# A change to a kernel

A Trainium2 kernel in raw Bass. Each change is traced through the code before it is run; then its result is given, and at the end why.

## The inputs

From the reference program:

~~~python
D_MODEL = 1024
BATCH = 1
SEQ = 512
DEPTH = 2
DEC_BATCH = 8
DEC_SEQ = 1
PAST_LEN = 512
PAGE_SIZE = 128
DEPTH_A = DEPTH // 2
DEPTH_B = DEPTH - DEPTH_A
A_HEAD = 64
A_HEADS = D_MODEL // A_HEAD
LORA_DECAY = 64
LORA_AAA = 64
LORA_MV = 32
LORA_GATE = 160
LNX_EPS = 64e-5
WINDOWS = (128, 512, 2048)
DILATIONS = (1, 4, 16)
N_GROUPS_B = len(WINDOWS)
B_HEAD = 64
B_HEADS_PER_GROUP = D_MODEL // B_HEAD
B_KV_HEADS = 4
B_REP = B_HEADS_PER_GROUP // B_KV_HEADS
QBLOCK = 128
N_BUCKETS = 32
MAX_DISTANCE = 2048
MOE_GROUPS = 4
MOE_EXPERTS_PER_GROUP = 4
MOE_EXPERTS = MOE_GROUPS * MOE_EXPERTS_PER_GROUP
MOE_TOP_K = 2
MOE_HIDDEN = 512
ALPHA = (2.0 * DEPTH) ** 0.25
BETA = (8.0 * DEPTH) ** -0.25
LN_EPS = 1e-5
kernel_name = 'yoco_rwkv7_dilated_hmoe_step'
~~~

## The kernel

This version passes the check below. Parts that the changes do not touch are left out, as marked.

~~~python
import math
from contextlib import ExitStack
import numpy as np
import concourse.bass as bass
from concourse import mybir
F32 = mybir.dt.float32
I32 = mybir.dt.int32
U32 = mybir.dt.uint32
ACT = mybir.ActivationFunctionType
ALU = mybir.AluOpType
AX = mybir.AxisListType.X
D = 1024
SEQ = 512
REQ = 8
ROWS = SEQ + REQ
TILES = 5
KT = D // 128
HALF = ROWS // 2
HEADS = 16
HD = 64
PAIRS = HEADS // 2
CHUNK = 64
CHUNKS = SEQ // CHUNK
EXPERTS = 16
# ... lines 25 to 29 left out
KVH = 4
REP = 4
NEG = -1.0e30
DECAY = -math.exp(-0.5)
RING = 6
SBUF_TOP = 229344
QUERY_SLOTS = (2, 3)
OTHER_SLOTS = (0, 1, 4, 5)
EXTRA = 8
SLOT = 2048
CAP = 96
SUBS = CAP // 32
# ... lines 42 to 45 left out
def tile_rows(t):
    return 128 if t < 4 else REQ
RKV_END = 12
TIME_OUT_END = RKV_END + 4
MOE0_END = TIME_OUT_END + 6 * EXPERTS
KV_END = MOE0_END + 6
ATT_OUT_END = KV_END + 16
MOE1_END = ATT_OUT_END + 6 * EXPERTS
# ... lines 54 to 59 left out
    def __init__(self):
        self.at, self.parts, self.n = {}, [], 0
    def add(self, name, a):
        full = np.zeros((128, a.shape[1]), np.float32)
        full[:a.shape[0]] = a
        self.at[name] = (self.n, a.shape[1])
        self.parts.append(full)
        self.n += a.shape[1]
# ... lines 68 to 84 left out
    own = [(0, True)] * 3
# ... lines 86 to 114 left out
    c.add("valid", np.stack([(np.arange(128) < tile_rows(t)) for t in range(TILES)], 1).astype(np.float32))
# ... lines 116 to 123 left out
class Core:
    def __init__(self, nc, stack, io):
        self.nc, self.io, self.stack = nc, io, stack
        self.names = 0
        self.layout = constants()
        self.banks = [stack.enter_context(nc.psum_tensor(f"bank{i}", [128, 512], F32)) for i in range(8)]
        self.const = self.sb(stack, "const", [128, self.layout.n])
        self.ring = self.sb(stack, "ring", [128, RING, SLOT])
        self.phase = []
        self.slots = [self.ring[:, i] for i in range(RING)]
        self.landed = [nc.alloc_semaphore(f"weights_landed{i}") for i in range(RING + EXTRA)]
        self.slot_free = nc.alloc_semaphore("weight_slot_free")
        self.router = self.sb(stack, "router", [128, 2, KT, 32])
        self.router_bias = self.sb(stack, "router_bias", [128, 2, 20])
        self.router_landed = nc.alloc_semaphore("router_landed")
        self.table = self.dram("rows", [ROWS, D])
        self.tokens = self.dram("tokens", [ROWS, D])
        self.tokens_stored = nc.alloc_semaphore("tokens_stored")
        self.lists = self.dram("lists", [PLACES, 1], I32)
        self.ids = self.sb(stack, "ids", [128, TILES], I32)
        self.no_ids = self.sb(stack, "no_ids", [128, PLACES // 128], I32)
        self.expert_out = self.dram("expert_out", [PLACES, D])
        self.issued = 0
        self.landing = [0] * (RING + EXTRA)
        self.held_by = [-1] * (RING + EXTRA)
        self.slot_of = []
        self.lands_at = []
        self.used = 0
    def sem(self, name):
        self.names += 1
        self.phase.append(self.nc.alloc_semaphore(f"{name}_{self.names}"))
        return self.phase[-1]
# ... lines 156 to 159 left out
    def sb(self, stack, name, shape, dt=F32):
        self.names += 1
        return stack.enter_context(self.nc.sbuf_tensor(f"{name}_{self.names}", shape, dt))
# ... lines 163 to 165 left out
    def c(self, name, rows=128):
        at, n = self.layout.at[name]
        return self.const[0:rows, at:at + n]
    def att(self, table, name, rows=128):
        layout, tile = table
        at, n = layout.at[name]
# ... lines 172 to 193 left out
def columns(w, at, n=256):
# ... lines 195 to 198 left out
    def __init__(self, core, chunks):
        self.core, self.chunks = core, chunks
    def oldest_when(self, issued, pool, n, ahead=()):
        held = list(self.core.held_by)
        at = self.core.issued
# ... lines 204 to 211 left out
        core = self.core
# ... lines 213 to 215 left out
def time_mix_projections(core, vecs, out, kk, feed, low_dram):
    nc, ps, io = core.nc, core.banks, core.io
    with ExitStack() as own:
# ... lines 219 to 224 left out
        place = {"r": 0, "w": 1, "a": 4, "g": 5, "k": 2, "v": 3}
        order = ("r", "w", "a", "g", "k", "v")
        room = flat(out["v"])
        w1 = room[:, 0:512].rearrange("p (k n) -> p k n", k=KT)
        a1 = room[:, 512:1024].rearrange("p (k n) -> p k n", k=KT)
        second, low = room[:, 1040:1040 + D], room[:, 2064:2064 + ROWS]
# ... lines 231 to 235 left out
        S = core.sem
        ident_in, x_in, shift_in, vectors_in = S("ident_landed"), [S(f"x_landed{t}") for t in range(TILES)], S("shift_landed"), S("vectors_landed")
        const_in, small_in = S("const_landed"), S("lowrank_weights_landed")
        turned, kept_lo, kept_hi, vec_turned, vec_kept, sh_turned = (
            S("x_turned"), S("x_copied_low"), S("x_copied_high"), S("vectors_turned"), S("vectors_copied"), S("shift_turned"))
# ... lines 241 to 244 left out
        kk_made, squared, summed, capped, logged, rooted = (
            S("kk_scaled"), S("kk_squared"), S("kk_summed"), S("kk_capped"), S("kk_logged"), S("kk_rooted"))
        decayed, gained, k_made, kk_done = S("decay_summed"), S("k_gain"), S("k_made"), S("kk_normed")
        LOW, GATE, WAK, VALUES = 8, 10, 12, 36
        core.used_at_block = core.used
# ... lines 250 to 522 left out
def time_mix_chunks(core, f, kk):
    nc, ps, io = core.nc, core.banks, core.io
    QUADS = PAIRS // 2
    with ExitStack() as own:
# ... lines 527 to 537 left out
        tiles = lambda name, n, view: [view(core.sb(own, f"{name}{i}", [128, 512])[:, :]) for i in range(n)]
        N, Tt, V, VS = tiles("N", 2, by_head), tiles("Tt", 2, by_quad), tiles("V", 3, by_quad), tiles("VS", 2, by_pair)
        T, M, WT = tiles("T", 1, by_pair)[0], tiles("M", 1, by_pair)[0], tiles("WT", 1, by_pair)[0]
        W, U = tiles("W", 1, by_quad)[0], tiles("U", 1, by_head)[0]
        X = core.sb(own, "X", [128, 2, QUADS, 32])[:, :, :, :]
# ... lines 543 to 562 left out
        S = core.sem
# ... lines 564 to 574 left out
        st_stored, step, step_pool, y_stored = S("state_piece_stored"), S("step"), S("step_pool"), S("step_y_stored")
        rows = (slice(0, 64), slice(64, 128))
        ident = core.c("ident")
        over = lambda name, shape: core.c(name).rearrange("p (o t) -> p o t", o=1).to_broadcast([128] + shape)
        over2 = lambda name: core.c(name).rearrange("p (o u t) -> p o u t", o=1, u=1).to_broadcast([128, QUADS, 2, CHUNK])
        at = lambda c: slice(c * CHUNK, (c + 1) * CHUNK)
# ... lines 581 to 785 left out
                def add(k, l):
                    dve.wait_ge(d_ready, 5 * k + l)
                    for hp in range(2):
                        t = blocks(Tt[k % 2][:, :, hp], l, 1)
                        dve.tensor_tensor(t, t, packed(piece(hp, 256, 32), l), ALU.subtract).then_inc(tt_new, 1)
# ... lines 791 to 993 left out
        done = core.sem("state_turned")
        copied, stored = core.sem("state_copied"), core.sem("state_stored")
        back, turned = core.sem("step_y_landed"), core.sem("step_y_turned")
# ... lines 997 to 1022 left out
    nc, ps, io = core.nc, core.banks, core.io
# ... lines 1024 to 1028 left out
        S = core.sem
        low_in, rows_in = S("gate_weights_landed"), S("rows_landed")
        scaled, product = S("r_scaled"), S("rk_product")
        centred, summed, varied, gated = S("centred"), S("bonus_summed"), S("variance"), S("gate_product")
        squared, logged, rooted = S("squared"), S("logged"), S("rooted")
        bonus, part, done = S("bonus"), S("norm_part"), S("gated")
        gate_pair = lambda kt: 1 if kt >= 4 and kt % 2 else 3
        core.used_at_block = core.used
# ... lines 1037 to 1153 left out
def request_products(pe, bank, x, w, at=0):
# ... lines 1155 to 1159 left out
def keep_busy(core, pe, bank, n):
    for _ in range(n):
        pe.matmul(bank[:, :], core.c("ident"), core.const[:, 0:512], start=True, stop=True)
def run_together(core, *stages):
    with core.nc.Block() as block:
# ... lines 1165 to 1180 left out
        @block.gpsimd
        def _(pool):
# ... lines 1183 to 1189 stand in the diff
    gain, shift = core.sb(own, "gain", [128, D]), core.sb(own, "shift", [128, D])
    stats, mv = core.sb(own, "stats", [128, TILES, 4, 6]), core.sb(own, "mv", [128, TILES, 4])
    shift_rows, shift_part, base = core.sb(own, "shift_rows", [KT, 128]), core.sb(own, "shift_part", [128, 20]), core.sb(own, "logit_base", [128, 20])
    spread = core.sb(own, "shift_spread", [128, KT, 20])
    S = core.sem
# ... lines 1195 to 1201 stand in the diff
    used_at_block = core.used
    def sync(sp):
        core.used_at_block = used_at_block
        feed.upto(sp, 0, stop, early_slots)
        for i, t in enumerate(order):
            sp.wait_ge(final, 2 * i + 2)
            sp.dma_start(core.tokens[128 * t:128 * t + tile_rows(t), :], final_rows[0:tile_rows(t), t, :]).then_inc(core.tokens_stored, 16)
        feed.upto(sp, 4, stop, early_slots)
        core.used_at_block = used_at_block + 4
    def tensor(pe):
        def turn(i):
# ... lines 1213 to 1216 left out
            for kt in range(KT):
# ... lines 1218 to 1221 left out
                if kt % 4 == 3:
                    ins.then_inc(turned, 1)
        def logits(i):
# ... lines 1225 to 1233 stand in the diff
        w = [as_k(256)(core.take_chunk(pe)) for _ in range(4)]
        for q in range(4):
            request_products(pe, ps[4 + q // 2], z, w[q], 256 * (q % 2)).then_inc(req, 1)
        for t in range(4):
            for q in range(4):
                if t:
                    pe.wait_ge(added, 4 * (t - 1) + q + 1)
# ... lines 1241 to 1251 stand in the diff
                    logits(t)
                for kt in range(KT):
                    ins = pe.matmul(ps[q][:, 0:256], z[:, kt, t * 128:(t + 1) * 128], w[q][:, kt, :],
                                    start=kt == 0, stop=kt == KT - 1)
# ... lines 1256 to 1263 stand in the diff
        def add_requests():
            for h in range(2):
                dve.wait_ge(req, 2 * h + 2)
                r = rows[0:REQ, 4, half(h)]
                dve.scalar_tensor_tensor(r, r, ALPHA, ps[4 + h][0:REQ, :], ALU.mult, ALU.add).then_inc(req_added, 1)
                for g in range(1, 4):
                    dve.wait_ge(req_added, 4 * h + g)
                    dve.tensor_tensor(r, r, ps[4 + h][32 * g:32 * g + REQ, :], ALU.add).then_inc(req_added, 1)
                dve.wait_ge(req_added, 4 * h + 4)
                dve.bn_stats(stats[0:REQ, 4, h, :], r).then_inc(st, 1)
        def add(t, q):
            dve.wait_ge(mm, 4 * t + q + 1)
            r = rows[:, t, quarter(q)]
            dve.scalar_tensor_tensor(r, r, ALPHA, ps[q][:, 0:256], ALU.mult, ALU.add).then_inc(added, 1)
            dve.wait_ge(added, 4 * t + q + 1)
            dve.bn_stats(stats[:, t, q, :], r).then_inc(st, 1)
# ... lines 1280 to 1294 left out
        def finish(i, h):
# ... lines 1296 to 1299 left out
            dve.wait_ge(turned, 2 * i + h + 1)
            dve.scalar_tensor_tensor(final_rows[0:n, t, half(h)], rows[0:n, t, half(h)], mv[0:n, t, 2:3], shift[0:n, half(h)],
                                     ALU.mult, ALU.add).then_inc(final, 1)
        def logits(i):
            t = order[i]
# ... lines 1305 to 1311 stand in the diff
        dve.wait_ge(sh_turned, 1)
        dve.tensor_tensor(spread[:, :, :], wr[:, :, 0:20], ps[7][:, 0:KT].rearrange("p (k o) -> p k o", o=1).to_broadcast([128, KT, 20]),
# ... lines 1314 to 1339 stand in the diff
            n = tile_rows(t)
            act.wait_ge(ag, 3 * i + 3)
            act.activation(mv[0:n, t, 2:3], mv[0:n, t, 3:4], ACT.Sqrt).then_inc(root, 1)
        def keep(i, h):
            t = order[i]
            n = tile_rows(t)
            act.wait_ge(turned, 2 * i + h + 1)
            src = ps[6 + h][:, :].rearrange("p (q t) -> p q t", q=4)[:, :, 0:n]
            act.activation(x[:, 4 * h:4 * h + 4, t * 128:t * 128 + n], src, ACT.Copy).then_inc(kept, 1)
        act.dma_start(shift_rows[:, :], io["ln_b"][layer, 0, :].rearrange("(k p) -> k p", p=128)).then_inc(sh, 16)
        act.dma_start(gain[:, :], io["ln_g"][layer, 0:1, :].to_broadcast([128, D])).then_inc(got, 16)
        act.dma_start(shift[:, :], io["ln_b"][layer, 0:1, :].to_broadcast([128, D])).then_inc(got, 16)
        roots(0)
        for t in range(4):
            keep(t, 0)
# ... lines 1355 to 1360 stand in the diff
    for r in range(2):
# ... lines 1362 to 1366 left out
def expert_chunks(io, layer):
# ... lines 1368 to 1377 left out
            chunks += [(lambda slot: slot.rearrange("p (k n) -> p k n", k=2), down[e - 1, :, 2 * j:2 * j + 2]) for j in range(2)]
# ... lines 1379 to 1385 stand in the diff
    sg = core.sb(own, "sg", [128, SUBS, 128])
    hid = core.sb(own, "hid", [128, SUBS, 128])
    hT = core.sb(own, "hT", [128, SUBS, 128])
    yo = [core.sb(own, f"yo{i}", [128, SUBS, 256]) for i in range(2)]
    v_y = core.sb(own, "spill_y", [128, 2, 256])
    plan = {"slots": core.sb(own, "slots", [128, 2, TILES], I32), "weights": core.sb(own, "weights", [128, 2, TILES]),
            "expert": core.sb(own, "expert", [128, SPILLS], I32), "spills": core.sb(own, "spills", [128, 1], I32)}
# ... lines 1393 to 1408 stand in the diff
    sf = core.sb(own, "sf", [128, 2, TILES])
# ... lines 1410 to 1416 stand in the diff
    order = (0, 4, 1, 2, 3) if kv else range(TILES)
    at_place = [order.index(t) for t in range(TILES)]
    d, ex, rk, scat = core.sem("route_dve"), core.sem("route_exp"), core.sem("ranks"), core.sem("ids_scattered")
    listed, lists_made, lists_landed, ids_made = core.sem("listed"), core.sem("first_lists_made"), core.sem("lists_landed"), core.sem("ids_made")
    xl, xt, xc = [core.sem(f"expert_rows_landed{i}") for i in range(2)], core.sem("x_turned"), core.sem("x_copied")
    gu, sd, gd, hd = core.sem("gate_up"), core.sem("sigmoid"), core.sem("gated"), core.sem("hidden")
    ht, hc = core.sem("hidden_turned"), core.sem("hidden_copied")
    yd, yc, ys = core.sem("down"), core.sem("down_copied"), [core.sem(f"down_stored{i}") for i in range(2)]
# ... lines 1425 to 1431 left out
    turned, kept = core.sem("rows_turned"), core.sem("turned_kept")
    req, req_added, mm, ev = core.sem("kv_request_product"), core.sem("kv_request_added"), core.sem("kv_product"), core.sem("kv_copied")
    k_turned, k_kept = core.sem("k_turned"), core.sem("k_copied")
    steps = {}
# ... lines 1436 to 1445 left out
    def vector(dve):
        def step(ins, name=None):
            ins.then_inc(d, 1)
            count["n"] += 1
            if name:
                steps[name] = count["n"]
# ... lines 1452 to 1507 stand in the diff
        dve.wait_ge(ex, 2)
        step(dve.tensor_reduce(s[:, :, 6:7], g[:, :, :, 1], AX, ALU.add))
# ... lines 1510 to 1512 left out
        step(dve.tensor_tensor(ge[:, :, :], core.c("spillno").rearrange("p (w e) -> p w e", e=16),
                               cnt[:, 2:3, :].to_broadcast([128, SPILLS, 16]), ALU.is_ge))
        step(dve.tensor_reduce(ef[:, :], ge[:, :, :], AX, ALU.add))
        step(dve.tensor_scalar(ef[:, :], ef[:, :], 15.0, None, ALU.min))
# ... lines 1517 to 1524 stand in the diff
        def gated(e, u):
            i = SUBS * e + u
# ... lines 1527 to 1529 left out
            if e:
                dve.wait_ge(ht, i - SUBS + 1)
            dve.tensor_tensor(hid[:, u], sg[:, u], ps[u][:, 128:256], ALU.mult).then_inc(hd, 1)
# ... lines 1533 to 1539 stand in the diff
            if e + 1 < EXPERTS:
                take(e + 1)
            gated(e, 2)
            take_hidden(e)
            if e == 3:
                dve.wait_ge(core.tokens_stored, 16 * TILES * (layer + 1))
# ... lines 1546 to 1608 left out
        def keep_keys(u, i):
            t = order[i]
            n = tile_rows(t)
            for h in range(2):
                dve.wait_ge(k_turned, 2 * u + h + 1)
                dst = kF[:, :, :, :].rearrange("p g a r -> p (g a) r")[:, 3 * h:3 * h + 3]
                src = ps[5 + h][:, 0:384].rearrange("p (j r) -> p j r", j=3)
# ... lines 1616 to 1624 left out
        if kv:
            kF, v0 = kv
# ... lines 1627 to 1639 left out
    def sync(sp):
# ... lines 1641 to 1649 left out
        with sp.Fori(0, SPILLS) as i:
            with sp.If(i < n):
                e = sp.value_load(plan["expert"][0:1, bass.ds(i, 1)], min_val=0, max_val=EXPERTS - 1)
                pick = lambda w: w[bass.ds(e, 1)].rearrange("o p k n -> (o p) k n")
# ... lines 1654 to 1664 left out
        for i in range(TILES + 1):
# ... lines 1666 to 1673 left out
            if kv and i:
                t = order[i - 1]
                sp.wait_ge(ev if t < 4 else req_added, 3 * (t + 1) if t < 4 else 12)
                for g in range(3):
# ... lines 1678 to 1684 left out
                    sp.dma_start(dst, keys_values[i - 1][0:tile_rows(t), g * 512:(g + 1) * 512]).then_inc(out, 16)
# ... lines 1686 to 1691 stand in the diff
        act.activation(s[:, :, 7:8], s[:, :, 5:6], ACT.Exp).then_inc(ex, 1)
        def sigmoid(e):
            for u in range(SUBS):
                i = SUBS * e + u
                act.wait_ge(gu, i + 1)
                if e:
                    act.wait_ge(hd, i - SUBS + 1)
# ... lines 1699 to 1754 left out
        def keep(i):
            t = order[i]
            n = tile_rows(t)
            for h in range(2):
                act.wait_ge(turned, 2 * i + h + 1)
                src = ps[5 + h][:, :].rearrange("p (q t) -> p q t", q=4)[:, :, 0:n]
                act.activation(x[:, 4 * h:4 * h + 4, t * 128:t * 128 + n], src, ACT.Copy).then_inc(kept, 1)
# ... lines 1762 to 1782 left out
        else:
            act.wait_ge(eps_set, 1)
# ... lines 1785 to 1808 stand in the diff
            i = SUBS * e + u
            if e:
                pe.wait_ge(hc, SUBS * e)
# ... lines 1812 to 1820 stand in the diff
                for u in range(SUBS):
                    for q in range(4):
                        ins = pe.matmul(ps[u][32 * q:32 * q + 32, 0:256], xT[:, kt, 32 * u:32 * u + 32], gate_up(w, kt % 2, q),
# ... lines 1824 to 1828 left out
                    if kt == KT - 1:
                        ins.then_inc(gu, 1)
        def down(e):
            w = [core.take_chunk(pe).rearrange("p (k n) -> p k n", k=2) for _ in range(2)]
# ... lines 1833 to 1838 stand in the diff
                    for r in range(4):
                        ins = pe.matmul(ps[3 + i % 2][32 * r:32 * r + 32, 0:256], hT[:, u, 32 * k:32 * k + 32],
                                        w[k // 2][:, k % 2, 256 * r:256 * r + 256], start=k == 0, stop=k == 3)
                    if u == SUBS - 1 and k == 1:
                        ins.then_inc(core.slot_free, 1)
# ... lines 1844 to 1850 stand in the diff
                if e + 1 < EXPERTS:
                    turn_x(e + 1)
# ... lines 1853 to 1963 left out
    def gpsimd(pool):
        def gather(e, ids):
# ... lines 1966 to 1974 stand in the diff
            for t in range(TILES):
                n = tile_rows(t)
                pool.indirect_dma_start(out=core.lists, out_offset=bass.IndirectOffsetOnAxis(ap=plan["slots"][0:n, k, t:t + 1], axis=0),
                                        in_=core.ids[0:n, t:t + 1], in_offset=None).then_inc(scat, 16)
        pool.wait_ge(scat, 16 * 2 * TILES)
        pool.dma_start(lists[0:CAP, :], core.lists[0:SPILL_AT, :].rearrange("(r e) o -> r (e o)", e=EXPERTS)).then_inc(lists_landed, 16)
# ... lines 1981 to 2004 left out
class BiasTables:
    def __init__(self, core, ac, rel):
        self.core, self.ac, self.rel = core, ac, rel
        self.parts = ((0, 384, 4), (384, 544, 1), (544, 704, 1))
        self.vecs = [core.dram(f"bias_copies{g}", [HEADS, 32, hi - lo + shift]) for g, (lo, hi, shift) in enumerate(self.parts)]
        self.stored = core.sem("bias_stored")
    def place(self, scope):
        self.near = self.core.sb(scope, "near", [128, KVH, 4, 256])
        self.far = self.core.sb(scope, "far", [128, KVH, 640])
        self.far_at = (0, 64, 192, 384)
        self.loads = 2 * 2 * (4 + 8)
# ... lines 2016 to 2026 left out
    def store(self, pool, kept):
        pool.wait_ge(kept, 3)
        for g, (lo, hi, _) in enumerate(self.parts):
            src = self.v[:, lo:hi].rearrange("h (o x) -> h o x", o=1).to_broadcast([HEADS, 32, hi - lo])
# ... lines 2031 to 2042 left out
def decode_and_prompt_attention(core, ac, qF, kF, v0, vcl, rel, bias, z, feed, rows):
    nc, ps, io = core.nc, core.banks, core.io
# ... lines 2045 to 2047 left out
    core.used_at_block = core.used
    by_row = lambda slot: slot.rearrange("p (r c) -> p r c", r=REQ)
    KT = core.slots[OTHER_SLOTS[0]].rearrange("p (j k) -> p j k", j=16)
# ... lines 2051 to 2054 left out
    got, one, made, bias_kept = core.sem("attention_constants_landed"), core.sem("one_row"), core.sem("bias_product"), core.sem("bias_kept")
    classes = core.sem("values_by_class_landed")
    with ExitStack() as own:
# ... lines 2058 to 2073 left out
        kt, kc, qb, sr = core.sem("keys_turned"), core.sem("keys_copied"), core.sem("masked_q"), core.sem("dec_scores")
        rs, rx, ri, rd, rt, rc = core.sem("dec_softened"), core.sem("dec_exp"), core.sem("dec_inverted"), core.sem("dec_probs"), core.sem("dec_turned"), core.sem("dec_turned_copied")
        ro, r2, rz, rk = core.sem("dec_out"), core.sem("dec_out_copied"), core.sem("dec_picked"), core.sem("dec_kept")
        landed = [core.sem(f"bias_landed{a}") for a in range(2)]
        sc, nr, sf, ex, iv, dv = core.sem("scores"), core.sem("near_added"), core.sem("softened"), core.sem("exps"), core.sem("inverted"), core.sem("probs")
        tu, pc, od, zc, back = core.sem("turned"), core.sem("turned_copied"), core.sem("out_ready"), core.sem("out_kept"), core.sem("rows_back")
        with nc.Block() as block:
# ... lines 2081 to 2311 left out
                def keep(p):
                    a, c, j = pairs[p]
                    dve.wait_ge(od, p + 1)
                    dst = z[:, 4 * a:4 * a + 4, c + 128 * j:c + 128 * j + 128:4].rearrange("p (s h) i -> p s i h", s=2)
                    dve.tensor_copy(dst, ps[6][:, 0:128].rearrange("p (s i h) -> p s i h", s=2, i=32)).then_inc(zc, 1)
# ... lines 2317 to 2371 left out
            def _(act):
# ... lines 2373 to 2382 left out
                for job in range(24):
# ... lines 2384 to 2387 left out
                    for h in range(2):
                        src = ps[2 * (job % 3) + h]
# ... lines 2390 to 2418 left out
def program(nc, io):
    with ExitStack() as st:
        core = Core(nc, st, io)
        vecs = core.sb(st, "vecs", [128, 104])
        low = nc.sbuf_base
# ... lines 2424 to 2432 left out
        feed = Feed(core, chunks)
        home = nc.alloc_sbuf_tensor_at("rows_home", [128, TILES, D], F32, offset=low + 4 * KT * ROWS)
        kF = nc.alloc_sbuf_tensor_at("kF", [128, 3, 2, ROWS], F32, offset=SBUF_TOP - 4 * (6 * ROWS + 1024))
        v0 = nc.alloc_sbuf_tensor_at("v0", [128, 4, 256], F32, offset=SBUF_TOP - 4 * 1024)
        early = nc.alloc_sbuf_tensor_at("x_early", [128, KT, ROWS], F32, offset=low)
        with ExitStack() as s1:
            f = {n: core.sb(s1, n, [128, KT, ROWS]) for n in "rkvaw"}
            with ExitStack() as s2:
# ... lines 2441 to 2446 left out
                rows = core.sb(s2, "rows", [128, TILES, D])
                time_mix_gate(core, vecs, f, kk, rows, feed, low_dram)
                rows_end = low + 4 * KT * ROWS + 4 * TILES * D
                dead = [rows_end + 4 * SLOT * i for i in range(3)] + [low + 5 * 4 * KT * ROWS + 4 * SLOT * i for i in range(2)]
                later = [low + 4 * 4 * KT * ROWS + 4 * SLOT * i for i in range(2)] + [low + 6 * 4 * KT * ROWS]
# ... lines 2452 to 2467 stand in the diff
            core.next_phase()
        rows = nc.alloc_sbuf_tensor_at("rows_again", [128, TILES, D], F32, offset=nc.sbuf_base)
        with ExitStack() as s1:
# ... lines 2471 to 2473 left out
            top = SBUF_TOP - 4 * SLOT * EXTRA
            core.add_slots(1, [top + 4 * SLOT * i for i in range(EXTRA)])
# ... lines 2476 to 2485 stand in the diff
_INS = ["x_prompt", "x_sample", "state_a_wkv", "state_a_shift", "cache_kv_g0", "cache_kv_g1", "cache_kv_g2",
# ... lines 2487 to 2505 left out
~~~

## The check

Each version is built for the chip and then run in the instruction-level simulator with its race detector on. The run must end, and the outputs must be finite and agree with the reference within bounds. A version can fail by a data race, a semaphore race, a deadlock, NaN or inf, wrong values, a read of memory that it has not written, or a refusal by the build. The simulator fills memory that was never written with NaN and refuses most reads of bytes that still belong to an earlier tile. The race detector takes semaphore waits and drains, with what follows from them, as order. Queue order serves between TensorE's matmuls and transposes, except in the row-tile case below; on another engine it does not order a compute instruction's write after an earlier compute instruction's read, whatever the distance. It also counts as data races, when nothing orders them, two engines on one PSUM bank and 32-partition quadrant, reads included; two matmuls from different row tiles of one tiling mode into one bank and quadrant; and two Pool instructions in which different Q7 cores both read or both write the same 16 partitions, the cores being counted from each operand's start partition. A wait on an engine's compute instruction covers its earlier compute instructions. Most reads of SBUF or PSUM bytes last written under another tensor's name are refused, padding included.

## Change 1, to the kernel above

~~~diff
--- before.py
+++ after.py
@@ -1183,7 +1183,67 @@
             for stage in stages:
                 if "gpsimd" in stage:
                     stage["gpsimd"](pool)
-def output_norm(core, own, z, rows, layer, feed, stop, final_rows, x, early_slots, L):
+class Routing:
+    def __init__(self, core, v_x, logits):
+        S = core.sem
+        self.logits = logits
+        self.picks = v_x[:, 0:2 * TILES * CAP].rearrange("p (u t c) -> p u t c", u=2, t=TILES)
+        self.cleared, self.done, self.selected = S("route_cleared"), S("route_step"), S("route_selected")
+        self.ranked, self.marked, self.picked = S("route_ranked"), S("route_marked"), S("route_picked")
+        self.steps = 0
+    def place(self, core, own, room):
+        by_tile = lambda a: a.rearrange("p (t e) -> p t e", t=TILES)
+        self.chosen, self.mine = core.sb(own, "chosen", [128, TILES, 16]), core.sb(own, "mine", [128, TILES, 16])
+        self.first, self.second = by_tile(room[:, 0:100]), by_tile(room[:, 100:200])
+        self.best, self.next = by_tile(room[:, 200:225]), by_tile(room[:, 225:250])
+        self.less, self.low, self.gap = room[:, 250:270], room[:, 270:275], by_tile(room[:, 275:295])
+    def clear(self, dve):
+        for a in (self.logits, self.chosen, self.mine, self.first, self.second, self.best, self.next):
+            dve.memset(a[:, 4, :], 0.0).then_inc(self.cleared, 1)
+        dve.wait_ge(self.cleared, 7)
+    def select(self, core, dve, i, t, n):
+        def step(ins):
+            self.steps += 1
+            ins.then_inc(self.done, 1)
+            dve.wait_ge(self.done, self.steps)
+        each = lambda a: a.rearrange("p (g e) -> p g e", e=4)
+        one = lambda a: a.rearrange("p (g o) -> p g o", o=1)
+        wide = lambda a: one(a).to_broadcast([n, 5, 4])
+        rank4 = core.c("rank16")[0:n, 0:4].rearrange("p (o e) -> p o e", o=1).to_broadcast([n, 5, 4])
+        scores, less, low = self.logits[0:n, t, :], self.less[0:n, :], self.low[0:n, :]
+        first, second = self.first[0:n, t, :], self.second[0:n, t, :]
+        for src, top, of in ((scores, self.best[0:n, t, :], first), (less, self.next[0:n, t, :], second)):
+            if of is second:
+                step(dve.scalar_tensor_tensor(less, first, 3.0 * NEG, scores, ALU.mult, ALU.add))
+            step(dve.tensor_reduce(one(top), each(src), AX, ALU.max))
+            step(dve.tensor_tensor(each(of), each(src), wide(top), ALU.is_equal))
+            step(dve.tensor_tensor(each(of), each(of), rank4, ALU.mult))
+            step(dve.tensor_reduce(one(low), each(of), AX, ALU.max))
+            step(dve.tensor_tensor(each(of), each(of), wide(low), ALU.is_equal))
+        chosen = self.chosen[0:n, t, :]
+        step(dve.tensor_tensor(chosen, first[:, 4:20], second[:, 4:20], ALU.add))
+        dve.tensor_tensor(each(chosen), each(chosen), one(first[:, 0:4]).to_broadcast([n, 4, 4]), ALU.mult).then_inc(self.selected, 1)
+    def rank(self, core, pe, i, order, bank):
+        for j in range(i):
+            pe.matmul(bank[:, 16 * i:16 * i + 16], core.c("ones"), self.chosen[:, order[j], :], start=j == 0, stop=False)
+        pe.wait_ge(self.selected, i + 1)
+        pe.matmul(bank[:, 16 * i:16 * i + 16], core.c("earlier"), self.chosen[:, order[i], :], start=i == 0, stop=True).then_inc(self.ranked, 1)
+    def pick(self, core, dve, i, t, n, bank):
+        dve.wait_ge(self.ranked, i + 1)
+        mine = self.mine[0:n, t, :]
+        dve.scalar_tensor_tensor(mine, bank[0:n, 16 * i:16 * i + 16], 1.0, self.chosen[0:n, t, :], ALU.add, ALU.mult).then_inc(self.marked, 1)
+        dve.wait_ge(self.marked, i + 1)
+        for e in range(2):
+            dve.tensor_tensor(self.picks[0:n, e, t, :], core.c("within")[0:n, :], mine[:, e:e + 1].to_broadcast([n, CAP]), ALU.is_equal).then_inc(self.picked, 1)
+    def gather(self, pe, i, t, n, rows, banks):
+        pe.wait_ge(self.picked, 2 * i + 1)
+        for kt in range(KT):
+            at = CAP * (kt % 4)
+            ins = pe.matmul(banks[kt // 4][:, at:at + CAP], rows[0:n, t, kt * 128:(kt + 1) * 128], self.picks[0:n, 0, t, :], start=i == 0, stop=i == 4)
+            if i == 4 and kt == 3:
+                ins.then_inc(self.gathered, 1)
+        return ins
+def output_norm(core, own, z, rows, layer, feed, stop, final_rows, x, early_slots, route):
     nc, ps, io = core.nc, core.banks, core.io
     order = (4, 0, 1, 2, 3)
     wr, br = core.router[:, layer], core.router_bias[:, layer]
@@ -1195,7 +1255,7 @@
     mm, added, req, req_added = S("out_product"), S("out_added"), S("request_product"), S("request_added")
     got, st, ag, root = S("norm_weights"), S("norm_stats"), S("norm_aggregated"), S("norm_root")
     scaled, final, turned, kept = S("norm_scaled"), S("norm_final"), S("rows_turned"), S("turned_kept")
-    sh_turned, kept_last = S("shift_turned"), S("last_turned_kept")
+    sh_turned, L = S("shift_turned"), route.logits
     sh, sp_made, sb_done, lg, lset = S("shift_landed"), S("shift_products"), S("shift_summed"), S("logits"), S("logits_set")
     half = lambda h: slice(512 * h, 512 * h + 512)
     quarter = lambda q: slice(256 * q, 256 * q + 256)
@@ -1225,9 +1285,7 @@
             t = order[i]
             n = tile_rows(t)
             for kt in range(KT):
-                if i == 4 and kt == 4:
-                    pe.wait_ge(kept_last, 1)
-                elif kt % 4 == 0:
+                if kt % 4 == 0:
                     pe.wait_ge(kept, 2 * i + kt // 4 + 1)
                 ins = pe.matmul(ps[4][0:n, 20 * t:20 * t + 20], x[:, kt, 128 * t:128 * t + n], wr[:, kt, 0:20], start=kt == 0, stop=kt == KT - 1)
             ins.then_inc(lg, 1)
@@ -1241,11 +1299,13 @@
                 if t == 0 and q == 1:
                     pe.wait_ge(sh, 16)
                     pe.transpose(ps[7][:, 0:KT], shift_rows[:, :], core.c("ident")[0:KT, 0:KT]).then_inc(sh_turned, 1)
-                if q == 2:
+                if q == (1 if t else 2):
                     if t == 0:
                         pe.wait_ge(sp_made, 1)
+                    else:
+                        route.rank(core, pe, t - 1, order, ps[5])
                     turn(t)
-                if q == 3:
+                if q == (2 if t else 3):
                     if t == 0:
                         pe.wait_ge(sp_made, 2)
                         pe.matmul(ps[5][:, 0:20], core.c("ones"), shift_part[:, :], start=True, stop=True).then_inc(sb_done, 1)
@@ -1256,8 +1316,9 @@
                 ins.then_inc(mm, 1)
             if t == 3:
                 pe.drain().then_inc(core.slot_free, 4)
-        pe.wait_ge(added, 13)
-        keep_busy(core, pe, ps[0], 3)
+        route.rank(core, pe, 3, order, ps[5])
+        pe.wait_ge(added, 14)
+        route.gather(pe, 0, 4, REQ, final_rows, ps)
         turn(4)
         logits(4)
     def vector(dve):
@@ -1305,7 +1366,13 @@
             n = tile_rows(t)
             dve.wait_ge(lg, i + 1)
             dve.scalar_tensor_tensor(L[0:n, t, :], ps[4][0:n, 20 * t:20 * t + 20], mv[0:n, t, 2:3], base[0:n, :], ALU.mult, ALU.add).then_inc(lset, 1)
-        dve.memset(L[:, 4, :], 0.0).then_inc(lset, 1)
+        def select(i):
+            logits(i)
+            dve.wait_ge(lset, i + 1)
+            route.select(core, dve, i, order[i], tile_rows(order[i]))
+        def pick(i):
+            route.pick(core, dve, i, order[i], tile_rows(order[i]), ps[5])
+        route.clear(dve)
         dve.wait_ge(core.router_landed, 16 * 8)
         add_requests()
         scale(0)
@@ -1314,26 +1381,27 @@
                           ALU.mult).then_inc(sp_made, 1)
         dve.wait_ge(sp_made, 1)
         dve.tensor_reduce(shift_part[:, :], spread[:, :, :].rearrange("p k c -> p c k"), AX, ALU.add).then_inc(sp_made, 1)
-        dve.wait_ge(lset, 1)
         for t in range(4):
             add(t, 0)
             add(t, 1)
             finish(t, 0)
             finish(t, 1)
-            add(t, 2)
-            if t == 0:
+            if t:
+                pick(t - 1)
+            else:
+                add(0, 2)
                 dve.wait_ge(sb_done, 1)
                 dve.tensor_tensor(base[:, :], ps[5][:, 0:20], br, ALU.add).then_inc(sp_made, 1)
                 dve.wait_ge(sp_made, 3)
-            logits(t)
+            select(t)
+            if t:
+                add(t, 2)
             add(t, 3)
             scale(t + 1)
+        pick(3)
         finish(4, 0)
-        dve.wait_ge(turned, 10)
-        dve.tensor_copy(x[:, 4:8, 3 * 128:4 * 128], ps[7][:, :].rearrange("p (q t) -> p q t", q=4)).then_inc(kept_last, 1)
         finish(4, 1)
-        logits(4)
-        dve.wait_ge(lset, 6)
+        select(4)
     def scalar(act):
         def roots(i):
             t = order[i]
@@ -1355,6 +1423,7 @@
             keep(t, 1)
             roots(t + 1)
         keep(4, 0)
+        keep(4, 1)
     return {"sync": sync, "tensor": tensor, "vector": vector, "scalar": scalar}
 def query_chunk(w, g, a, b):
     views, parts = [], []
@@ -1379,7 +1448,7 @@
     return chunks
 def gate_up(slot, i, q):
     return slot.rearrange("p (m k n) -> p m k n", m=2, k=2)[:, :, i, 128 * q:128 * q + 128]
-def expert_layer(core, own, v_x, L, ahead, rows, x, layer, stores, feed, stop, next_stop, kv=None):
+def expert_layer(core, own, v_x, route, ahead, rows, x, layer, stores, feed, stop, next_stop, final_rows, kv=None):
     nc, ps, io = core.nc, core.banks, core.io
     xe = [core.sb(own, f"xe{i}", [128, D]) for i in range(2)]
     xT = core.sb(own, "xT", [128, KT, CAP])
@@ -1393,16 +1462,13 @@
     every = range(RING + EXTRA)
     s = core.sb(own, "s", [128, TILES, 8])
     g = core.sb(own, "g", [128, TILES, 4, 2])
-    room = v_y[:, :, :].rearrange("p u k -> p (u k)")
-    best, second = room[:, 0:25], room[:, 25:50]
-    first_of, second_of, less = room[:, 50:150], room[:, 150:250], room[:, 250:350]
-    low, group, gap = room[:, 350:375], room[:, 375:395], room[:, 395:415]
+    route.place(core, own, v_y[:, :, :].rearrange("p u k -> p (u k)"))
+    route.gathered = core.sem("first_rows_gathered")
+    first_copied = core.sem("first_rows_copied")
+    gap = route.gap
     le = core.sb(own, "le", [128, 2, TILES, 16])
-    chosen = core.sb(own, "chosen", [128, TILES + 1, 16])
-    summed = core.sb(own, "summed", [128, 16 * (TILES + 1)])
-    at = summed[:, :].rearrange("p (e s) -> p s e", e=16)
-    mine = core.sb(own, "mine", [128, TILES, 16])
-    first = core.sb(own, "first_lists", [128, 2], I32)
+    mine = core.sb(own, "places", [128, TILES, 16])
+    first = core.sb(own, "first_list", [128, 1], I32)
     lists = core.sb(own, "lists", [128, EXPERTS], I32)
     v_list = core.sb(own, "spill_list", [128, 1], I32)
     cnt = core.sb(own, "cnt", [128, 5, 16])
@@ -1410,7 +1476,6 @@
     ef = core.sb(own, "ef", [128, SPILLS])
     over = hid[:, :, :].rearrange("p u k -> p (u k)")[:, 0:112].rearrange("p (e k) -> p e k", e=16)
     ge = hT[:, :, :].rearrange("p u k -> p (u k)")[:, 0:16 * SPILLS].rearrange("p (w e) -> p w e", e=16)
-    picks = v_x[:, 0:2 * TILES * CAP].rearrange("p (u t c) -> p u t c", u=2, t=TILES)
     stats, mv = core.sb(own, "stats", [128, TILES, 2, 6]), core.sb(own, "mv", [128, TILES, 4])
     eps, eps_set = core.sb(own, "eps", [128, 1]), core.sem("eps_set")
     gain, shift = xe
@@ -1452,56 +1517,35 @@
             dve.wait_ge(d, count["n"])
         def by_tile(a):
             return a.rearrange("p (o e) -> p o e", o=1).to_broadcast([128, TILES, a.shape[1]])
-        step(dve.memset(chosen[:, 0, :], 0.0))
-        by_group = lambda a: a.rearrange("p (t o) -> p t o", o=1).to_broadcast([128, 5 * TILES, 4])
-        each = lambda a: a.rearrange("p (t e) -> p t e", e=4)
         one = lambda a: a.rearrange("p (t o) -> p t o", o=1)
-        tiles = lambda a: a.rearrange("p (t e) -> p t e", t=TILES)
-        scores = L[:, :, :].rearrange("p t e -> p (t e)")
-        rank4 = core.c("rank16")[:, 0:4].rearrange("p (o e) -> p o e", o=1).to_broadcast([128, 5 * TILES, 4])
-        for k, (src, top, of) in enumerate(((scores, best, first_of), (less, second, second_of))):
-            if k:
-                step(dve.scalar_tensor_tensor(less, first_of, 3.0 * NEG, scores, ALU.mult, ALU.add))
-            step(dve.tensor_reduce(one(top), each(src), AX, ALU.max))
-            step(dve.tensor_tensor(each(of), each(src), by_group(top), ALU.is_equal))
-            step(dve.tensor_tensor(each(of), each(of), rank4, ALU.mult))
-            step(dve.tensor_reduce(one(low), each(of), AX, ALU.max))
-            step(dve.tensor_tensor(each(of), each(of), by_group(low), ALU.is_equal))
-        step(dve.tensor_tensor(tiles(group), tiles(first_of)[:, :, 0:4], one(core.c("valid")).to_broadcast([128, TILES, 4]), ALU.mult))
         picked = lambda a: a.rearrange("p t (g e) -> p t g e", g=4)
-        in_group = tiles(group).rearrange("p t (g o) -> p t g o", o=1).to_broadcast([128, TILES, 4, 4])
-        step(dve.tensor_tensor(chosen[:, 1:TILES + 1, :], tiles(first_of)[:, :, 4:20], tiles(second_of)[:, :, 4:20], ALU.add))
-        step(dve.tensor_tensor(picked(chosen[:, 1:TILES + 1, :]), picked(chosen[:, 1:TILES + 1, :]), in_group, ALU.mult), "selected")
-        step(dve.tensor_tensor(g[:, :, :, 0], L[:, :, 0:4], tiles(best)[:, :, 0:1].to_broadcast([128, TILES, 4]), ALU.subtract), "group_logits")
-        step(dve.tensor_tensor(tiles(gap), tiles(second)[:, :, 1:5], tiles(best)[:, :, 1:5], ALU.subtract))
-        step(dve.tensor_tensor(gap, gap, group, ALU.mult))
-        step(dve.tensor_reduce(s[:, :, 5:6], tiles(gap), AX, ALU.add), "pair_logit")
+        in_group = route.first[:, :, 0:4].rearrange("p t (g o) -> p t g o", o=1).to_broadcast([128, TILES, 4, 4])
+        route.pick(core, dve, 4, 3, 128, ps[5])
+        step(dve.tensor_tensor(g[:, :, :, 0], route.logits[:, :, 0:4], route.best[:, :, 0:1].to_broadcast([128, TILES, 4]), ALU.subtract), "group_logits")
+        step(dve.tensor_tensor(gap, route.next[:, :, 1:5], route.best[:, :, 1:5], ALU.subtract))
+        step(dve.tensor_tensor(gap, gap, route.first[:, :, 0:4], ALU.mult))
+        step(dve.tensor_reduce(s[:, :, 5:6], gap, AX, ALU.add), "pair_logit")
+        dve.wait_ge(xt, 2)
+        dve.tensor_copy(xT[:, 4:8, :], ps[1][:, 0:4 * CAP].rearrange("p (q t) -> p q t", q=4)).then_inc(xc, 2)
+        dve.wait_ge(listed, 1)
+        dve.tensor_copy(first[0:CAP, 0:1], ps[3][0:CAP, 0:1]).then_inc(lists_made, 1)
         dve.wait_ge(rk, 1)
-        step(dve.tensor_tensor_scan(summed[:, :], core.c("carry"), ps[5][:, 0:16 * (TILES + 1)], 0.0, ALU.mult, ALU.add))
-        dve.wait_ge(rk, 2)
-        step(dve.tensor_tensor(le[:, 0], ps[4][:, 0:80].rearrange("p (t e) -> p t e", t=TILES), at[:, 0:TILES, :], ALU.add))
-        step(dve.scalar_tensor_tensor(mine[:, :, :], le[:, 0], 1.0, chosen[:, 1:TILES + 1, :], ALU.add, ALU.mult))
-        for e in range(2):
-            step(dve.tensor_tensor(picks[:, e], by_tile(core.c("within")), mine[:, :, e:e + 1].to_broadcast([128, TILES, CAP]), ALU.is_equal), f"picked{e}")
-        step(dve.tensor_tensor(over[:, :, :], at[:, TILES, :].rearrange("p (e o) -> p e o", o=1).to_broadcast([128, 16, 7]),
-                               core.c("steps").rearrange("p (o k) -> p o k", o=1).to_broadcast([128, 16, 7]), ALU.is_gt))
+        step(dve.tensor_tensor(over[:, :, :], ps[4][:, 0:16].rearrange("p (e o) -> p e o", o=1).to_broadcast([128, 16, 7]),
+                               core.c("steps").rearrange("p (o k) -> p o k", o=1).to_broadcast([128, 16, 7]), ALU.is_gt), "counted")
         step(dve.tensor_reduce(cnt[:, 1], over[:, :, :], AX, ALU.add))
         step(dve.tensor_tensor_scan(cnt[:, 2], core.c("ones")[:, 0:16], cnt[:, 1], 0.0, ALU.mult, ALU.add))
         step(dve.tensor_tensor(cnt[:, 3], cnt[:, 2], cnt[:, 1], ALU.subtract))
         step(dve.tensor_scalar(cnt[:, 3], cnt[:, 3], float(SPILL), float(SPILL_AT - CAP), ALU.mult, ALU.add))
-        dve.wait_ge(listed, 1)
-        dve.tensor_copy(first[0:CAP, 0:1], ps[6][0:CAP, 0:1]).then_inc(lists_made, 1)
+        step(dve.tensor_scalar(le[:, 0], route.mine[:, :, :], -1.0, None, ALU.add))
         step(dve.tensor_scalar(le[:, 1], le[:, 0], float(CAP), None, ALU.is_ge))
         step(dve.scalar_tensor_tensor(mine[:, :, :], le[:, 0], float(EXPERTS), by_tile(core.c("place")), ALU.mult, ALU.add))
         step(dve.tensor_tensor(le[:, 0], le[:, 0], by_tile(cnt[:, 3]), ALU.add))
         step(dve.tensor_tensor(le[:, 0], le[:, 0], mine[:, :, :], ALU.subtract))
         step(dve.tensor_tensor(le[:, 0], le[:, 0], le[:, 1], ALU.mult))
         step(dve.tensor_tensor(le[:, 0], le[:, 0], mine[:, :, :], ALU.add))
-        dve.wait_ge(listed, 2)
-        dve.tensor_copy(first[0:CAP, 1:2], ps[7][0:CAP, 0:1]).then_inc(lists_made, 1)
         dve.tensor_copy(core.ids[:, :], core.c("ids")).then_inc(ids_made, 1)
-        for k, of in enumerate((first_of, second_of)):
-            step(dve.tensor_tensor(picked(le[:, 1]), picked(tiles(of)[:, :, 4:20]), in_group, ALU.mult))
+        for k, of in enumerate((route.first, route.second)):
+            step(dve.tensor_tensor(picked(le[:, 1]), picked(of[:, :, 4:20]), in_group, ALU.mult))
             step(dve.tensor_tensor(le[:, 1], le[:, 0], le[:, 1], ALU.mult))
             step(dve.tensor_reduce(sf[:, k], le[:, 1], AX, ALU.add))
             step(dve.tensor_copy(plan["slots"][:, k, :], sf[:, k, :]), f"slots{k}")
@@ -1517,8 +1561,7 @@
         step(dve.tensor_copy(plan["expert"][:, :], ef[:, :]))
         step(dve.tensor_copy(plan["spills"][:, :], cnt[:, 2, 15:16]), "plan")
         def take(e):
-            if e:
-                dve.wait_ge(gu, SUBS * e)
+            dve.wait_ge(gu, SUBS * e)
             for h in range(2):
                 dve.wait_ge(xt, 2 * e + h + 1)
                 dve.tensor_copy(xT[:, 4 * h:4 * h + 4, :], ps[5 + h][:, :].rearrange("p (q t) -> p q t", q=4)[:, :, 0:CAP]).then_inc(xc, 1)
@@ -1533,7 +1576,6 @@
         def take_hidden(e):
             dve.wait_ge(ht, SUBS * e + SUBS)
             dve.tensor_copy(hT[:, :, :], ps[7][:, 0:128 * SUBS].rearrange("p (u k) -> p u k", u=SUBS)).then_inc(hc, SUBS)
-        take(0)
         for e in range(EXPERTS):
             gated(e, 0)
             gated(e, 1)
@@ -1686,6 +1728,8 @@
                     count += 16
         sp.wait_ge(out, count)
     def scalar(act):
+        act.wait_ge(route.gathered, 1)
+        act.activation(xT[:, 0:4, :], ps[0][:, 0:4 * CAP].rearrange("p (q t) -> p q t", q=4), ACT.Copy).then_inc(first_copied, 1)
         act.wait_ge(d, steps["group_logits"])
         act.activation(g[:, :, :, 1], g[:, :, :, 0], ACT.Exp).then_inc(ex, 1)
         act.wait_ge(d, steps["pair_logit"])
@@ -1785,24 +1829,27 @@
             for i in range(TILES):
                 moments(i)
     def tensor(pe):
-        keep_busy(core, pe, ps[0], 4)
-        pe.wait_ge(d, steps["selected"])
-        pe.matmul(ps[5][:, 0:16 * (TILES + 1)], core.c("ones"), chosen[:, :, :].rearrange("p s e -> p e s"), start=True, stop=True).then_inc(rk, 1)
-        pe.matmul(ps[4][:, 0:80], core.c("earlier"), chosen[:, 1:TILES + 1, :].rearrange("p t e -> p (t e)"), start=True, stop=True).then_inc(rk, 1)
-        for e in range(2):
-            pe.wait_ge(d, steps[f"picked{e}"])
-            for t in range(TILES):
-                ins = pe.matmul(ps[6 + e][0:CAP, 0:1], picks[:, e, t, :], core.c("ids")[:, t:t + 1], start=t == 0, stop=t == TILES - 1)
-            ins.then_inc(listed, 1)
-        keep_busy(core, pe, ps[0], 4)
-        pe.wait_ge(lists_made, 2)
+        pe.wait_ge(route.marked, 4)
+        for i in range(1, 4):
+            if i == 3:
+                route.rank(core, pe, 4, (4, 0, 1, 2, 3), ps[5])
+            route.gather(pe, i, i - 1, 128, final_rows, ps)
+        route.gather(pe, 4, 3, 128, final_rows, ps).then_inc(xt, 2)
+        pe.wait_ge(route.picked, 10)
+        for t in range(TILES):
+            n = tile_rows(t)
+            ins = pe.matmul(ps[3][0:CAP, 0:1], route.picks[0:n, 1, t, :], core.c("ids")[0:n, t:t + 1], start=t == 0, stop=t == TILES - 1)
+        ins.then_inc(listed, 1)
+        for t in range(TILES):
+            ins = pe.matmul(ps[4][:, 0:16], core.c("ones"), route.chosen[:, t, :], start=t == 0, stop=t == TILES - 1)
+        ins.then_inc(rk, 1)
         def turn_x(e):
-            pe.wait_ge(xl[e % 2], 16 * (e // 2) + 16)
+            pe.wait_ge(xl[e % 2], 16 * ((e + 1) // 2))
             for h in range(2):
                 for q in range(4):
                     kt = 4 * h + q
                     ins = pe.transpose(ps[5 + h][:, q * 128:q * 128 + CAP], xe[e % 2][0:CAP, kt * 128:(kt + 1) * 128], core.c("ident")[0:CAP, 0:CAP])
-                    if e and kt == 0:
+                    if kt == 0:
                         ins.then_inc(core.slot_free, 1)
                 ins.then_inc(xt, 1)
         def turn_hidden(e, u):
@@ -1812,9 +1859,12 @@
             pe.wait_ge(hd, i + 1)
             pe.transpose(ps[7][:, 128 * u:128 * u + 128], hid[:, u], core.c("ident")).then_inc(ht, 1)
         def gate_and_up(e):
-            pe.wait_ge(xc, 2 * e + 2)
             if e:
+                pe.wait_ge(xc, 2 * e + 2)
                 pe.wait_ge(hd, SUBS * e)
+            else:
+                pe.wait_ge(first_copied, 1)
+                pe.wait_ge(xc, 2)
             for kt in range(KT):
                 if kt % 2 == 0:
                     w = core.take_chunk(pe)
@@ -1833,6 +1883,9 @@
             for u in range(SUBS):
                 i = SUBS * e + u
                 pe.wait_ge(hc, i + 1)
+                if i == 0:
+                    pe.wait_ge(lists_made, 1)
+                    pe.wait_ge(d, steps["counted"])
                 if i >= 2:
                     pe.wait_ge(yc, i - 1)
                 for k in range(4):
@@ -1844,7 +1897,6 @@
                 ins.then_inc(yd, 1)
         pe.sem_inc(v["x_turned"], 1)
         pe.sem_inc(v["slot_free"], 6)
-        turn_x(0)
         for e in range(EXPERTS + 1):
             if e < EXPERTS:
                 gate_and_up(e)
@@ -1966,9 +2018,8 @@
             pool.indirect_dma_start(out=xe[e % 2][0:CAP, :], out_offset=None, in_=core.tokens,
                                     in_offset=bass.IndirectOffsetOnAxis(ap=ids, axis=0)).then_inc(xl[e % 2], 16)
         pool.wait_ge(core.tokens_stored, 16 * TILES * (layer + 1))
-        for e in range(2):
-            pool.wait_ge(lists_made, e + 1)
-            gather(e, first[0:CAP, e:e + 1])
+        pool.wait_ge(lists_made, 1)
+        gather(1, first[0:CAP, 0:1])
         pool.wait_ge(ids_made, 1)
         for k in range(2):
             pool.wait_ge(d, steps[f"slots{k}"])
@@ -2452,16 +2503,17 @@
                 core.add_slots(0, dead + later)
                 v_x = nc.alloc_sbuf_tensor_at("spill_x0", [128, D], F32, offset=dead[2] + 4 * SLOT)
                 L = nc.alloc_sbuf_tensor_at("logits0", [128, TILES, 20], F32, offset=dead[2] + 4 * SLOT + 4 * D)
+                route = Routing(core, v_x, L)
                 early_slots = range(RING + len(dead))
                 ahead = [(core.used, MOE0_END, early_slots), (core.used + 4, MOE0_END, early_slots)]
-                norm = output_norm(core, s2, f["w"], rows, 0, feed, MOE0_END, home, early, early_slots, L)
+                norm = output_norm(core, s2, f["w"], rows, 0, feed, MOE0_END, home, early, early_slots, route)
         to_table = lambda t: [core.table[t * 128:t * 128 + tile_rows(t), :]]
         core.sb(st, "x_room", [128, KT, ROWS])
         x = early
         with ExitStack() as s1:
             core.sb(s1, "rows_fence", [128, (later[-1] + 4 * SLOT - low) // 4 - KT * ROWS])
             rows = home
-            experts = expert_layer(core, s1, v_x, L, ahead, rows, x, 0, to_table, feed, MOE0_END, KV_END, (kF, v0))
+            experts = expert_layer(core, s1, v_x, route, ahead, rows, x, 0, to_table, feed, MOE0_END, KV_END, home, (kF, v0))
             assert nc.sbuf_base <= SBUF_TOP - 4 * (6 * ROWS + 1024)
             run_together(core, norm, experts)
             core.slots = core.slots[0:RING]
@@ -2476,10 +2528,11 @@
             every = range(RING + EXTRA)
             ahead = [(core.used, MOE1_END, every), (core.used + 4, MOE1_END, every)]
             v_x, L = core.sb(s1, "spill_x", [128, D]), core.sb(s1, "logits", [128, TILES, 20])
-            norm = output_norm(core, s1, x, rows, 1, feed, MOE1_END, rows, x, every, L)
+            route = Routing(core, v_x, L)
+            norm = output_norm(core, s1, x, rows, 1, feed, MOE1_END, rows, x, every, route)
             yp, ys = io["y_prompt"][0], io["y_sample"].rearrange("r o d -> r (o d)")
             to_outputs = lambda t: [yp[t * 128:(t + 1) * 128, :] if t < 4 else ys]
-            experts = expert_layer(core, s1, v_x, L, ahead, rows, x, 1, to_outputs, feed, MOE1_END, MOE1_END)
+            experts = expert_layer(core, s1, v_x, route, ahead, rows, x, 1, to_outputs, feed, MOE1_END, MOE1_END, rows)
             assert nc.sbuf_base <= top
             run_together(core, norm, experts)
             core.next_phase()
~~~

### Trace

1. Hunks in order.
- New `Routing` class: names `chosen`, `mine`, `picks` (in `v_x`), `first`, `second`, `best`, `next`, `less`, `low`, `gap` (in `v_y`); semaphores `cleared`, `done`, `selected`, `ranked`, `marked`, `picked`; methods that write the bank passed as `bank` (ps[5]) and ps[0], ps[1].
- `output_norm` takes `route`; `kept_last` goes, and `L` becomes `route.logits`.
- PE `logits`: the `kept_last` branch goes.
- PE main loop: for t >= 1, `rank(t - 1)` and `turn(t)` move to q == 1, and `logits(t)` to q == 2. The tail adds rank(3) and `gather(0)`, with `added` 14.
- DVE: `clear`, `select`, `pick`; the order of adds changes. ACT: `keep(4, 1)`.
- `expert_layer`: batch selection goes; expert 0's rows come from matmuls in ps[0], ps[1]; lists in ps[3], counts in ps[4]; `first` shrinks to one column; `take(0)`, `turn_x(0)` and gather 0 go; `xl` counts shift.
- `program` builds `Routing` in both phases.

2. Sizes. `picks` takes 2 * 5 * 96 = 960 columns of the 1024 in `v_x`. The `room` cuts end at 295 of 512 columns. For layer 0, `spill_x0` starts at low + 16640 + 20480 + 24576 = low + 61696 and is 4096 bytes; the logits follow in 400 bytes, to low + 66192. `f["w"]`, the live z, starts at low + 4 * 16640 = low + 66560. It closes: 66192 is below 66560.

3. Do the unwritten rows of tile 4 reach a reader? `clear` zeroes tile 4 of all seven arrays on 128 partitions, then waits for 7. `picks` tile 4 is written on 8 rows and read with `0:n`, n = 8, in both `gather` and the list matmul. `within` and `rank16` are sliced to n. Closed by those slices.

4. Expert 0's hand-over. `turn_x(1)` waits `xl[1]` at 16 * (2 // 2) = 16, e = 2 waits `xl[0]` at 16, e = 3 waits `xl[1]` at 32; the Pool issues gather 1 first, so these counts fit. `xc` gets 2 from the copy of ps[1], and `gate_and_up(0)` waits for `first_copied` 1 and `xc` 2 before it writes ps[0]. ps[3] is read by the `first` copy and ps[4] by `over`; `down(0)` waits for `lists_made` 1 and `counted`. The counts close.

5. The tail. `gather(0)` overwrites ps[0] and ps[1] after `added` 14. The DVE's adds run (3,0) = 13, (3,1) = 14, so both banks have been read. It also reads tile 4 of `final_rows`; `picked` 1 follows `finish` of tile 4 on the DVE. Closed by `pe.wait_ge(added, 14)` and `pe.wait_ge(self.picked, 1)`.

6. ps[5] between `rank` and `pick`: is every PE write ordered after the DVE's earlier read? `rank` is:
`for j in range(i): pe.matmul(bank[:, 16 * i:16 * i + 16], ...)`
`pe.wait_ge(self.selected, i + 1)`
The wait comes after the first i matmuls. For i = 0 there are none in front. rank(0) at t = 1, q = 1 waits `selected` 1, which follows the DVE's read of ps[5] into `base`. That trip closes.

7. rank(1), at t = 2, q = 1. The PE's waits up to it: `added >= 4 * 1 + 1 + 1 = 6` at the top of that trip, rank(0)'s `selected` 1, and from `logits(1)` `kept` 4. The DVE at t = 1 issues add(1,0) = 5, add(1,1) = 6, finish(1,0), finish(1,1), then pick(0), then select(1). So `added` 6 is reached before pick(0) starts. `kept` 4 comes from ACT's keep(1,1), which needs `turned` 4 and earlier root work for tile index 1, all before pick(0) as well. Waits hidden in `turn(1)` cannot cover pick(0), since finish(1,h) waits on `turned` from it and precedes pick(0). `turn(2)` comes after rank(1).

8. So the PE may issue `matmul(bank[:, 16:32], ones, chosen tile 4, start=True)` into ps[5] while the DVE executes `scalar_tensor_tensor(mine, bank[0:8, 0:16], ...)` of pick(0). Does anything order them the other way? pick(0) waits `ranked` 1 and, through finish, `turned` 4; neither is given by rank(1). The columns differ, 0:16 against 16:32, but the bank is the same and partitions 0 to 7 lie in quadrant 0, which the 128-partition matmul also writes. The Trainium skill's page on PSUM says a TensorE write and a VectorE read of one bank and quadrant collide even at disjoint columns. This is an unordered bank conflict.

9. Later trips repeat it. rank(2) at t = 3, q = 1 runs two matmuls after `added` 10, and pick(1) follows add(2,1) = 10. rank(3) runs three matmuls with only `added` 12 behind it from the t = 3, q = 3 trip, and pick(2) comes after add(3,1) = 14. For rank(4) the expert stage has `pe.wait_ge(route.marked, 4)` in front, so that one is ordered after pick(3).

10. The accumulation of `gather`. At i = 0, four matmuls of 96 columns go into each of ps[0] and ps[1], all with `start=True`, and the groups stay open over i = 1 to 4. The same page says a starting matmul clears the written-bits of the whole 2 KiB bank in its quadrants. After kt = 3 only columns 288 to 383 have their bits set. At i = 1, kt = 0 with `start=False` therefore overwrites columns 0 to 95, dropping tile 4's share; likewise kt = 1, 2 and 4, 5, 6. If a request token is among expert 0's first 96, six eighths of its row are lost. That would be wrong values, dependent on whether a request routes to expert 0.

11. Operand legality. The `select` chain works in SBUF only; `pick` takes one PSUM input plus SBUF; `one(first[:, 0:4])` is [n, 4, 1] broadcast to [n, 4, 4]. Every step waits on `done`. No refusal follows from these.

12. Ranking. Step 8's conflict lies on every schedule as an unordered pair and is met in the first output norm, before any output is compared. Step 10 shows up only in values and depends on the routing. Forecast: the race detector reports the PE's early `rank` matmul against the DVE's read of ps[5] in `pick`.

Verdict before the run: it fails with a data race (chance of passing: 4 in 100).

### Result

The version failed with a data race.

~~~text
PsumBankConflict: PSUM bank conflict (core 0): PE WRITE(bank5) and the earlier DVE READ(bank5) both use PSUM bank 5, partitions 0-31, and nothing orders them: the earlier instruction is DVE instruction #512 and engine PE is only synchronized with DVE instructions through #508.
Prior Instruction I-5880 : DVE TensorScalarPtr wait:S[route_ranked_163]>=1 out=[dt.float32@mine_210_set+64:[[80, 8], [1, 16]]] in=[dt.float32@bank5_set:[[512, 8], [1, 16]], 1, dt.float32@chosen_209_set+64:[[80, 8], [1, 16]]] op0=AluOpType.add reverse0=False op1=AluOpType.mult reverse1=False apply_transpose=False is_tensor_scalar_addr=False is_scalar_tensor_tensor=True is_tensor_tensor_scan=False negate_second_output=False  update:S[route_marked_164]++1
Current Instruction I-7772 :  PE Matmult wait:S[out_added_175]>=6 out=[dt.float32@bank5_set+16:[[512, 128], [1, 16]]] in=[dt.float32@chosen_209_set+64:[[80, 128], [1, 16]], dt.float32@const_1_set+1376:[[2114, 128], [1, 128]]] start_tensor_calc=True stop_tensor_calc=False tile_size=(128, 128) tile_position=(0, 0) 
~~~

## Trying a fix

Step 8 found it: PE I-7772, behind only `out_added_175` >= 6, writes bank5+16 while nothing orders DVE #512, `pick(0)`'s bank5 read, before it; PE knows the DVE through #508. `selected` must be awaited before `rank`'s loop. Step 10's lost partial sums are mended too.

~~~diff
--- before.py
+++ after.py
@@ -1225,7 +1225,7 @@
         dve.tensor_tensor(each(chosen), each(chosen), one(first[:, 0:4]).to_broadcast([n, 4, 4]), ALU.mult).then_inc(self.selected, 1)
     def rank(self, core, pe, i, order, bank):
+        pe.wait_ge(self.selected, i + 1)
         for j in range(i):
             pe.matmul(bank[:, 16 * i:16 * i + 16], core.c("ones"), self.chosen[:, order[j], :], start=j == 0, stop=False)
-        pe.wait_ge(self.selected, i + 1)
         pe.matmul(bank[:, 16 * i:16 * i + 16], core.c("earlier"), self.chosen[:, order[i], :], start=i == 0, stop=True).then_inc(self.ranked, 1)
     def pick(self, core, dve, i, t, n, bank):
@@ -1240,5 +1240,5 @@
         for kt in range(KT):
             at = CAP * (kt % 4)
-            ins = pe.matmul(banks[kt // 4][:, at:at + CAP], rows[0:n, t, kt * 128:(kt + 1) * 128], self.picks[0:n, 0, t, :], start=i == 0, stop=i == 4)
+            ins = pe.matmul(banks[kt // 4][:, at:at + CAP], rows[0:n, t, kt * 128:(kt + 1) * 128], self.picks[0:n, 0, t, :], start=i == 0 and kt % 4 == 0, stop=i == 4)
             if i == 4 and kt == 3:
                 ins.then_inc(self.gathered, 1)
@@ -1373,5 +1373,4 @@
         def pick(i):
             route.pick(core, dve, i, order[i], tile_rows(order[i]), ps[5])
-        route.clear(dve)
         dve.wait_ge(core.router_landed, 16 * 8)
         add_requests()
@@ -1382,4 +1381,6 @@
         dve.wait_ge(sp_made, 1)
         dve.tensor_reduce(shift_part[:, :], spread[:, :, :].rearrange("p k c -> p c k"), AX, ALU.add).then_inc(sp_made, 1)
+        dve.wait_ge(sp_made, 2)
+        route.clear(dve)
         for t in range(4):
             add(t, 0)
~~~

`select(i)` follows `pick(i - 1)` on the DVE, so `selected` i + 1 orders every `rank` write; the same wait already stood there, so no deadlock is added. One start per gather bank keeps the other sums. In layer 0 `spill_y` likely overlaps the tail of `spread`, which would overwrite cleared `first` columns, so `clear` moves behind the reduction. Left-out spill code may still rely on old `xl` counts, and another overlap may show. Chance of passing: 66 in 100.

The patched version stopped with an error in the simulator.

~~~text
RuntimeError: I-7957: start=False matmul into bank0 outside an open accumulation group in that PSUM bank (none started, already stopped, or the data belongs to another group): missing start=True?
~~~

### A second try, on top of the first

The run got past the `rank` conflict, so that cause held; the patch to `gather` fell short. I-7957 writes bank0 with `start=False` outside an open group. With `start=i == 0 and kt % 4 == 0`, the matmul of kt 0 opens a group on columns 0 to 95 only. That of kt 1 then goes to columns 96 to 191, which no group of the bank has opened. Giving every kt its own start returns to step 10: the later starts clear the bits of sums that are still open. The fault is the change's tile-by-tile `gather`, which keeps four groups open in one bank. A repair must finish one group before the next starts in that bank: kt outside, the five tiles inside, after the fifth `pick`, hence `picked` 9.

~~~diff
--- before.py
+++ after.py
@@ -1236,10 +1236,12 @@
         for e in range(2):
             dve.tensor_tensor(self.picks[0:n, e, t, :], core.c("within")[0:n, :], mine[:, e:e + 1].to_broadcast([n, CAP]), ALU.is_equal).then_inc(self.picked, 1)
-    def gather(self, pe, i, t, n, rows, banks):
-        pe.wait_ge(self.picked, 2 * i + 1)
+    def gather(self, pe, order, rows, banks):
+        pe.wait_ge(self.picked, 9)
         for kt in range(KT):
             at = CAP * (kt % 4)
-            ins = pe.matmul(banks[kt // 4][:, at:at + CAP], rows[0:n, t, kt * 128:(kt + 1) * 128], self.picks[0:n, 0, t, :], start=i == 0 and kt % 4 == 0, stop=i == 4)
-            if i == 4 and kt == 3:
+            for i, t in enumerate(order):
+                n = tile_rows(t)
+                ins = pe.matmul(banks[kt // 4][:, at:at + CAP], rows[0:n, t, kt * 128:(kt + 1) * 128], self.picks[0:n, 0, t, :], start=i == 0, stop=i == 4)
+            if kt == 3:
                 ins.then_inc(self.gathered, 1)
         return ins
@@ -1319,5 +1321,4 @@
         route.rank(core, pe, 3, order, ps[5])
         pe.wait_ge(added, 14)
-        route.gather(pe, 0, 4, REQ, final_rows, ps)
         turn(4)
         logits(4)
@@ -1832,9 +1833,6 @@
     def tensor(pe):
         pe.wait_ge(route.marked, 4)
-        for i in range(1, 4):
-            if i == 3:
-                route.rank(core, pe, 4, (4, 0, 1, 2, 3), ps[5])
-            route.gather(pe, i, i - 1, 128, final_rows, ps)
-        route.gather(pe, 4, 3, 128, final_rows, ps).then_inc(xt, 2)
+        route.rank(core, pe, 4, (4, 0, 1, 2, 3), ps[5])
+        route.gather(pe, (4, 0, 1, 2, 3), final_rows, ps).then_inc(xt, 2)
         pe.wait_ge(route.picked, 10)
         for t in range(TILES):
~~~

Each group now starts, takes five tiles and stops before the next start in its bank; a later start clears bits, not finished data. `rank(4)` still comes before the wait for `picked` 9, so the DVE can reach it, and `gathered` and `xt` keep their counts. Gathering starts later, but expert 0's rows still come from matmuls. Expert-stage faults that were never reached remain the risk, left-out spill counts and overlapping scratch above all. Chance of passing: 72 in 100.

The patched version passed the check.

The run confirms both cures together; the patched version was not run on a chip. Moving `clear` was not tested alone and guesses at left-out sizes. "which no group of the bank has opened" is false: kt 0 opened bank 0's group, and its `stop=i == 4` closed it before kt 1. So "must finish one group" is false; one stop per bank suffices. `picked` 9 over-orders, giving up gathering by tile; `added` 14 is left over.

## Why change 1 failed

Bank and quadrant decide the first case, by the message's rule and the PSUM page of the Trainium skill; disjoint columns do not help. Before the change, `pe.wait_ge(d, steps["selected"])` stood in front of all ranking matmuls, and none came after a read of their results. On a chip such an overlap raises PSUM_COLLISION and can return wrong data to the reader, if the two meet in time; not run.

The second fault is one of flags. The simulator keeps an open group per bank and quadrant, so sums that stay open together in one bank and quadrant share its start and its stop: only the first matmul may start, and only the last may stop. Sums that are finished one after another, as in the patched version, may each start and stop. On the chip only the extra starts do harm; the stop flag changes nothing there.

The trace in hindsight. The forecast was right. Steps 7 and 8 decided it: `added` 6 is reached before `pick(0)`. Step 7 reasoned past the left-out body of `turn`; the message settles that nothing unseen orders the pair.

Step 2 is incomplete: it asks whether the `room` cuts fit in `v_y`, not whether those bytes are free while the output norm runs, when `clear` and `select` now write them. The patched version moves `clear` behind the reduction of `spread`, likely one of the tensors that lie there in layer 0; no run tested that by itself. Step 3's "Closed" rests on the same gap, since the zeroed rows must also stay as they are until they are read.

Step 10's loss of sums was not run as the change wrote it. Step 12 says that it shows up only in values; that holds for the chip, but the simulator's message also names data that "belongs to another group", so the simulator may refuse such a matmul before any value is compared. The first try opened each bank's group once, at kt 0 and kt 4, but at i = 4 also stopped it there, with three more kt to come; the simulator refused that. The patched version starts and stops one group per kt in turn. The later trips of step 9, `rank(2)` against `pick(1)` and `rank(3)` against `pick(2)`, gave no message of their own; the wait for `selected`, now in front, covers them.

To carry over. When a per-tile matmul into a shared PSUM bank is put in a loop with a vector read of earlier columns, check that the first matmul of each trip, not only the last, waits for the previous trip's read. Where several sums stay open together in one bank and quadrant, check too that only the first matmul starts and, for the simulator, that only the last stops.
